# A change to a kernel

A Trainium2 kernel in raw Bass. Each change is traced through the code before it is run; then its result is given, and at the end why.

## The inputs

From the reference program:

~~~python
D_MODEL = 1024
BATCH = 1
SEQ = 256
DEPTH = 2
HGRN_HEADS = 4
HGRN_DIM = 128
HGRN_WIDTH = HGRN_HEADS * HGRN_DIM
RET_HEADS = 4
RET_DIM = 128
RET_WIDTH = RET_HEADS * RET_DIM
SWA_Q_HEADS = 8
SWA_KV_HEADS = 2
SWA_DIM = 64
SWA_Q_WIDTH = SWA_Q_HEADS * SWA_DIM
SWA_KV_WIDTH = SWA_KV_HEADS * SWA_DIM
WINDOW = 128
SWA_BLOCK = 128
N_BRANCHES = 3
CHUNK = 64
ROPE_THETA = 10000.0
N_MEM = 256
X_HEADS = 4
X_DIM = D_MODEL // X_HEADS
PEER_HEADS = 8
PEER_N_KEYS = 128
PEER_N_EXPERTS = PEER_N_KEYS * PEER_N_KEYS
PEER_TOPK = 16
PEER_QDIM = 256
PEER_HALF = PEER_QDIM // 2
PEER_TOK_BLOCK = 128
EPS = 1e-6
NEG_BIG = -1e30
TINY = 1e-30
IN_SIZES = (HGRN_WIDTH,) * 4 + (RET_WIDTH,) * 4 + (SWA_Q_WIDTH, SWA_KV_WIDTH, SWA_KV_WIDTH, N_BRANCHES * D_MODEL)
IN_COLS = int(sum(IN_SIZES))
IN_SPLITS = tuple(int(c) for c in np.cumsum(IN_SIZES)[:-1])
kernel_name = 'hybrid_hgrn2_retnet_swa_peer'
_drawn_inputs = setup_inputs
def setup_inputs(seed: int = 0) -> dict:
    key = jax.random.key(seed)
    ks = jax.random.split(key, 24)
    f32 = jnp.float32
    nrm = lambda k, shape, scale: jax.random.normal(k, shape, f32) * scale
    gain = lambda k, shape: 1.0 + 0.02 * jax.random.normal(k, shape, f32)
    offset = jax.random.randint(ks[2], (BATCH, 1), 0, 4096, dtype=jnp.int32)
    positions = offset + jnp.arange(SEQ, dtype=jnp.int32)[None, :]
    return {
        'x': nrm(ks[0], (BATCH, SEQ, D_MODEL), 1.0),
        'mem': nrm(ks[1], (BATCH, N_MEM, D_MODEL), 1.0),
        'positions': positions,
        'ln_mix': gain(ks[3], (DEPTH, D_MODEL)),
        'w_in': nrm(ks[4], (DEPTH, D_MODEL, IN_COLS), D_MODEL ** -0.5),
        'lb_param': nrm(ks[5], (DEPTH, HGRN_WIDTH), 1.0),
        'hgrn_norm': gain(ks[6], (DEPTH, HGRN_WIDTH)),
        'swa_sinks': nrm(ks[7], (DEPTH, SWA_Q_HEADS), 0.5),
        'w_br_hgrn': nrm(ks[8], (DEPTH, HGRN_WIDTH, D_MODEL), HGRN_WIDTH ** -0.5),
        'w_br_ret': nrm(ks[9], (DEPTH, RET_WIDTH, D_MODEL), RET_WIDTH ** -0.5),
        'w_br_swa': nrm(ks[10], (DEPTH, SWA_Q_WIDTH, D_MODEL), SWA_Q_WIDTH ** -0.5),
        'w_out': nrm(ks[11], (DEPTH, D_MODEL, D_MODEL), D_MODEL ** -0.5),
        'ln_xq': gain(ks[12], (DEPTH, D_MODEL)),
        'ln_xkv': gain(ks[13], (DEPTH, D_MODEL)),
        'w_xq': nrm(ks[14], (DEPTH, D_MODEL, D_MODEL), D_MODEL ** -0.5),
        'w_xk': nrm(ks[15], (DEPTH, D_MODEL, D_MODEL), D_MODEL ** -0.5),
        'w_xv': nrm(ks[16], (DEPTH, D_MODEL, D_MODEL), D_MODEL ** -0.5),
        'w_xo': nrm(ks[17], (DEPTH, D_MODEL, D_MODEL), D_MODEL ** -0.5),
        'ln_ffn': gain(ks[18], (DEPTH, D_MODEL)),
        'peer_wq': nrm(ks[19], (DEPTH, D_MODEL, PEER_HEADS * PEER_QDIM), D_MODEL ** -0.5),
        'peer_keys': nrm(ks[20], (DEPTH, 2, PEER_HEADS, PEER_N_KEYS, PEER_HALF), PEER_HALF ** -0.5),
        'peer_u': nrm(ks[21], (DEPTH, PEER_N_EXPERTS, D_MODEL), D_MODEL ** -0.5),
        'peer_v': nrm(ks[22], (DEPTH, PEER_N_EXPERTS, D_MODEL), PEER_HEADS ** -0.5),
        'ln_final': gain(ks[23], (D_MODEL,)),
    }
def setup_inputs(seed=0):
    import zlib
    import numpy as np
    out = dict(_drawn_inputs(seed))
    spreads = {}
    factors = {'swa_sinks': 4.165, 'ln_xq': 3.651, 'ln_xkv': 3.042, 'ln_final': 2.904}
    for name, (base, spread) in spreads.items():
        noise = np.random.default_rng([zlib.crc32(name.encode()), seed]).standard_normal(out[name].shape)
        drawn = base * np.exp(spread * noise) if base else spread * noise
        out[name] = jnp.asarray(drawn.astype(out[name].dtype))
    for name, factor in factors.items():
        out[name] = (out[name] * factor).astype(out[name].dtype)
    return out
~~~

## The kernel

This version passes the check below. Parts that the changes do not touch are left out, as marked.

~~~python
from contextlib import ExitStack
import numpy as np
import concourse.bass as bass
from concourse import mybir
ALU = mybir.AluOpType
ACT = mybir.ActivationFunctionType
AX = mybir.AxisListType
F32 = mybir.dt.float32
F32R = mybir.dt.float32r
BF16 = mybir.dt.bfloat16
I32 = mybir.dt.int32
U32 = mybir.dt.uint32
P = 128
# ... lines 14 to 16 left out
NT = T // P
DEPTH = 2
EPS = 1e-6
TINY = 1e-30
NEG_BIG = -1e30
HEADS = 4
SWA_DIM = 64
N_MEM = 256
XH = 4
PH = 8
# ... lines 27 to 33 stand in the diff
BATCHES = T // BATCH
# ... lines 35 to 41 stand in the diff
G_BR0, G_LATE, G_BR1, G_BR2 = 15, 16, 17, 18
G_BR = (G_BR0, G_BR1, G_BR2)
G_OUT, G_XK, G_XQ, G_XV, G_XO = 19, 21, 23, 25, 27
G_WQ = 29
G_AHEAD = 33
G_MAIN = G_AHEAD + AHEAD // SLOTS
N_MAIN = (NK - AHEAD) // 2
G_TAIL = G_MAIN + N_MAIN
N_TAIL = AHEAD // SLOTS
GROUPS = G_TAIL + N_TAIL
# ... lines 52 to 60 left out
def lay_constants():
# ... lines 62 to 67 left out
    def rotation(dim):
        r = np.zeros((P, P), f)
# ... lines 70 to 77 left out
    decay = np.zeros((P, HEADS, 3 * P))
# ... lines 79 to 83 left out
    level = np.zeros((P, 7, P), np.int32)
    for i, m in enumerate(LEVELS[1:8]):
        level[:, i] = (s // (2 * m) == t // (2 * m)) & ((s // m) % 2 == 0) & ((t // m) % 2 == 1)
    window = np.zeros((P, 3 * P), f)
# ... lines 88 to 94 left out
def build(nc, a):
    ctx = ExitStack()
    with ctx:
        def sb(name, shape, dt=F32):
            return ctx.enter_context(nc.sbuf_tensor(name, shape, dt))
        sems = {}
        def sem(name):
            if name not in sems:
                sems[name] = ctx.enter_context(nc.semaphore(name))
            return sems[name]
        x = sb("x", [P, KC, T])
        ring = sb("ring", [P, SLOTS, D])
# ... lines 107 to 113 stand in the diff
        iota_f = sb("iota_f", [P, P])
        ones = sb("ones", [P, P])
        zeros = sb("zeros", [P, P], BF16)
        smalls = sb("smalls", [P, DEPTH, 44])
        small = sb("small", [P, 44])
        gains = {"mix": 0, "xq": 8, "xkv": 16, "ffn": 24}
        hgain = small[:, 32:36]
        sink = small[:, 36:44]
        lower_all = sb("lower_all", [P, DEPTH, HEADS])
        low = sb("low", [P, HEADS])
        oml = sb("oml", [P, HEADS])
        gfin = sb("gfin", [P, KC])
        eps = sb("eps", [P, 1])
        rinv = sb("rinv", [P, T])
        minv = sb("minv", [P, N_MEM])
        negm = sb("negm", [P, 8])
        mx = sb("mx", [P, 8])
        rsum = sb("rsum", [P, 8])
        esink = sb("esink", [P, 8])
        arena = sb("arena", [P, 27392])
        def part(at, *shape, dt=F32, of=arena):
            n = int(np.prod(shape)) // (2 if dt is BF16 else 1)
            v = of[:, at:at + n]
            if of is arena and dt is not F32:
                v = v.bitcast(dt)
            if len(shape) == 1:
                return v
            names = "abcd"[:len(shape)]
            return v.rearrange(f"p ({' '.join(names)}) -> p {' '.join(names)}",
                               **{k: n for k, n in zip(names, shape)})
# ... lines 144 to 147 left out
        rv = part(4608, NT, 512)
# ... lines 149 to 152 left out
        hi = part(9728, NT, 512)
# ... lines 154 to 156 left out
        wv = part(14336, NT, P)
# ... lines 158 to 189 left out
        xv = part(18688, NT, D)
        keys = part(20736, 2 * PH, NK)
        actv = part(0, AHEAD, T)
        kscore = part(10240, 2, NT, SLOTS, NK)
        pq = part(14336, 2 * SLOTS, T)
        cand = part(16640, PH, TOPK * TOPK)
        candw = part(18688, PH, TOPK * TOPK)
        hot = part(20736, P, TOPK, dt=BF16)
        cidx = part(21760, PH, TOPK, dt=U32)
        cij = part(21888, 2, P, dt=U32)
        cijb = part(22144, 2, P, dt=BF16)
        cbest = part(22272, NT, PH, TOPK)
        gsum = part(22528, NT, PH)
        work = part(22784, NT, SLOTS, NK)
        best = part(23808, NT, PH, 2, TOPK)
        idx = part(24320, NT, PH, 2, TOPK, dt=U32)
        idxb = part(24832, NT, PH, 2, TOPK, dt=BF16)
        sel = part(25088, NT, 3, P)
# ... lines 208 to 215 stand in the diff
        branch_r = [part(0, 3, HEADS, T, of=o_r), part(3072, 3, HEADS, T, of=o_r)]
        mn_r = [part(0, KC, N_MEM, of=o_r), part(2048, KC, N_MEM, of=o_r)]
        xo_r = mn_r
        hr = [h_r[:, 0], h_r[:, 1]]
        gated_r = [part(0, 2, T, of=o_r), part(512, 2, T, of=o_r)]
        bank = ctx.enter_context(nc.psum_tensor("banks", [P, 8, 512], F32))
        four = bank[:, 0:4, :]
        def pview(b, banks, pattern, **k):
            return bank[:, b:b + banks, :].rearrange("p b n -> p (b n)").rearrange(pattern, **k)
        def tile_out(n):
# ... lines 226 to 232 stand in the diff
            return ap.unsqueeze(axis).to_broadcast(s)
        def loaded(eng, g, s):
            eng.wait_ge(sem(f"slot{s}_loaded"), (g + 1) * 16)
        def used(eng, g, s):
            eng.wait_ge(sem(f"slot{s}_used"), g + 2)
        block = ctx.enter_context(nc.Block())
        @block.sync
        def _(sp):
            for dst, src in ((x[:, :, :], a["x"]), (mem, a["mem"]), (smalls[:, :, :], a["small"]),
                             (lbp, a["lb"]), (gfin[:, :], a["gfin"]), (freq[:, :], a["c_freq"]), (ident[:, :], a["c_ident"]), (iota_f[:, :], a["c_iota"])):
                sp.dma_start(dst, src).then_inc(sem("consts"), 16)
            def load(g, s):
                sp.dma_start(ring[:, s, :], a["stream"][bass.ds(g * SLOTS + s, 1)].rearrange("a p n -> (a p) n")
                             ).then_inc(sem(f"slot{s}_loaded"), 16)
# ... lines 247 to 251 left out
            with sp.Fori(0, DEPTH) as l:
                def gate_tile(j, parity):
                    sp.wait_ge(sem("multiplied"), l * NK + j * GB - GB)
                    sp.dma_start(gate_tiles[:, parity], a["gates"][:, :, bass.ds(j * GB, GB), :].rearrange("c p b t -> p c b t")
                                 ).then_inc(sem(f"gate{parity}_loaded"), 16)
                def refills(g, slots=range(SLOTS)):
                    for s in slots:
                        refill(l * GROUPS + g, s)
                with sp.Fori(1, G_MAIN + 1) as g:
                    refills(g)
                for parity in range(2):
                    sp.wait_ge(sem(f"gates_kept{parity}"), l * 128 + 144)
                sp.dma_start(gate_tiles[:, 0], a["gates"][:, :, 0:GB, :].rearrange("c p b t -> p c b t")
                             ).then_inc(sem("gate0_loaded"), 16)
                refills(G_MAIN + 1)
                sp.dma_start(gate_tiles[:, 1], a["gates"][:, :, GB:2 * GB, :].rearrange("c p b t -> p c b t")
                             ).then_inc(sem("gate1_loaded"), 16)
                with sp.Fori(0, N_MAIN // 8 - 1) as i:
                    for r in range(2):
                        for k in range(4):
                            refills(G_MAIN + 2 + 4 * r + k + i * 8)
# ... lines 273 to 275 left out
                gate_tile(N_MAIN // 4, 0)
                for k in range(2, -1, -1):
                    refills(G_TAIL - k)
                with sp.Fori(0, N_TAIL // 4 - 1) as i:
                    for r in range(2):
                        refills(G_TAIL + 1 + r * 2 + i * 4, (0, 1))
                        gate_tile(N_MAIN // 4 + 1 + r + i * 2, 1 - r)
                        refills(G_TAIL + 1 + r * 2 + i * 4, (2, 3))
                        refills(G_TAIL + 2 + r * 2 + i * 4)
                refills(GROUPS - 3, (0, 1))
                gate_tile(NK // GB - 1, 1)
                refills(GROUPS - 3, (2, 3))
                refills(GROUPS - 2)
                refills(GROUPS - 1)
                refills(GROUPS)
# ... lines 291 to 294 left out
        @block.gpsimd
        def _(pool):
            def low_part(g, s):
                pool.wait_ge(sem(f"high{s}"), g + 1)
                pool.tensor_tensor(w_lo[:, s, :], ring[:, s, :], w_hi[:, s, :], ALU.subtract
                                   ).then_inc(sem(f"low{s}"), 1)
# ... lines 301 to 311 stand in the diff
        def _(pe):
            pe.wait_ge(sem("consts"), N_CONST)
            pe.wait_ge(sem("setup_dve"), 2)
            pe.sem_inc(sem("spread"), 2)
            for s in range(SLOTS):
                pe.sem_inc(sem(f"slot{s}_used"), 1)
            def rms_sums(src, chunks, ready, at, out):
                pe.wait_ge(ready, at)
# ... lines 320 to 323 left out
            def rms_pairs(at):
                for k in range(KC):
                    if k % 2 == 0:
                        pe.wait_ge(sem("squared"), at + k // 2 + 1)
                    m = pe.matmul(bank[:, 6, 0:T], ones[:, :], square[:, k, :], start=(k == 0), stop=(k == KC - 1))
                m.then_inc(sem("summed"), 1)
            with pe.Fori(0, DEPTH) as l:
                def ev(name, n=1, per=1):
                    pe.wait_ge(sem(name), l * per + n)
                def settle():
                    pe.sem_inc(sem("pe_settled"), 1)
                def wait_tile(g, s):
                    pe.wait_ge(sem(f"low{s}"), l * GROUPS + g + 1)
# ... lines 337 to 356 left out
                def token_pair(g, s, n, src):
                    wait_tile(g, s)
                    wait_tile(g, s + 1)
                    for t in range(NT):
# ... lines 361 to 372 left out
                def groups(g0, count, n0, tile, src):
                    settle()
                    with pe.Fori(0, count) as i:
                        group(g0 + i, n0 + i * SLOTS, tile, src)
                rms_pairs(l * SQUARES)
                with pe.Fori(0, 2) as i:
# ... lines 379 to 429 left out
                def window_turn(half):
                    ev("win_probs", half + 1, 2)
                    for j in range(4):
                        for n in range(3):
                            m = pe.transpose(bank[:, j, n * P:(n + 1) * P], wp[:, j, n * P:(n + 1) * P], ident[:, :])
# ... lines 435 to 461 left out
                def level(i, left=left, right=right):
                    ev("level_ready", i + 1, 9)
                    for j in range(HEADS * NT):
# ... lines 465 to 503 left out
                settle()
                with pe.Fori(0, 2) as i:
# ... lines 506 to 515 left out
                for hd in range(XH):
                    all_free(T_XQ + 2 * hd + 2)
                    for t in range(NT):
# ... lines 519 to 522 left out
                settle()
                with pe.Fori(0, 2) as i:
# ... lines 525 to 527 left out
                for hd in range(XH):
                    for t in range(NT):
                        for c in range(2):
                            m = pe.transpose(xt[:, hd, c, t * P:(t + 1) * P],
                                             xp[:, hd * 2 + t, c * P:(c + 1) * P], ident[:, :])
# ... lines 533 to 542 left out
                def square_sum(k):
                    pe.wait_ge(sem("squared"), l * SQUARES + 5 + k + 1)
                    return pe.matmul(bank[:, 6, 0:T], ones[:, :],
                                     square[:, k, :] if isinstance(k, int) else
                                     square[:, bass.ds(k, 1), :].rearrange("p a t -> p (a t)"),
                                     start=False, stop=True, skip_group_check=True)
                pe.matmul(bank[:, 6, 0:T], zeros[:, :], bc(zeros[:, :], 1, 2), start=True, stop=True)
                with pe.Fori(0, 2) as i:
# ... lines 551 to 556 left out
                def key_scores(i, r):
                    pe.wait_ge(sem("bank_free"), l * TILES + T_WQ + (i * 2 + r + 1) * SLOTS + 2)
                    pe.wait_ge(sem("keys_out"), l * 4 + i * 2 + r + 1)
                    for t in range(NT):
                        for k in range(SLOTS):
                            m = pe.matmul(bank[:, 2 * r + t, k * P:(k + 1) * P],
                                          pq[:, r * SLOTS + k, t * P:(t + 1) * P],
                                          keys[:, bass.ds((i * 2 + r) * SLOTS + k, 1), :].rearrange("p a n -> p (a n)"),
# ... lines 565 to 567 left out
                settle()
                with pe.Fori(0, 2) as i:
# ... lines 570 to 576 left out
                def up(g, s, b, parity):
                    wait_tile(g, s)
                    pe.wait_ge(sem("up_free"), l * NK + b + 1)
                    for k in range(KC):
                        m = product3(tile_out(parity), weights(s, k), [v[:, k, :] for v in hr], k == 0, k == KC - 1)
                    m.then_inc(sem(f"slot{s}_used"), 1)
                def up_group(i):
                    for s in range(SLOTS):
                        up(G_AHEAD + i, s, i * SLOTS + s, s)
# ... lines 586 to 599 stand in the diff
                    for t in range(BATCH):
# ... lines 601 to 616 stand in the diff
                    for t in range(NT):
                        for u, v in ((0, 0), (1, 0), (0, 1)):
                            for half in range(2):
                                m = pe.matmul(bank[:, 2 * t + half, :], gated_r[v][:, parity, t * P:(t + 1) * P],
                                              (w_hi, w_lo)[u][:, s, half * 512:(half + 1) * 512],
                                              start=False, stop=True, skip_group_check=True)
                    m.then_inc(sem(f"slot{s}_used"), 1)
                settle()
                with pe.Fori(0, N_MAIN) as i:
                    for r in range(2):
                        up(G_MAIN + i, 2 * r, AHEAD + i * 2 + r, r)
                        down(G_MAIN + i, 2 * r + 1, i * 2 + r, r)
                settle()
                with pe.Fori(0, N_TAIL) as i:
                    for s in range(SLOTS):
                        down(G_TAIL + i, s, NK - AHEAD + i * SLOTS + s, s % 2)
                pe.wait_ge(sem("up_free"), l * NK + NK + 2)
                for t in range(NT):
                    ev(f"y_out{t}")
                    for k in range(KC):
                        m = pe.transpose(bank[:, 4 + k // 2, (k % 2) * T + t * P:(k % 2) * T + (t + 1) * P],
                                         y_rows[:, t, k * P:(k + 1) * P], ident[:, :])
# ... lines 639 to 642 left out
        def _(act):
# ... lines 644 to 661 left out
            for parity in range(2):
                act.sem_inc(sem(f"gates_kept{parity}"), 16)
# ... lines 664 to 671 left out
            with act.Fori(0, DEPTH) as l:
                def ev(name, n=1, per=1):
                    act.wait_ge(sem(name), l * per + n)
                def copied(n):
                    act.wait_ge(sem("bank_free"), l * TILES + n + 2)
                def split_next(g, s):
                    used(act, l * GROUPS + g, s)
                    high_part(l * GROUPS + g + 1, s)
                def parts(src, dst, made, at, per, done):
                    ev(made, at, per)
# ... lines 682 to 692 left out
                def evac(g, s, dst):
                    used(act, l * GROUPS + g, s)
                    act.activation(dst, tile_out(s).rearrange("p (a t) -> p a t", a=dst.shape[1]), ACT.Copy
                                   ).then_inc(sem("bank_free"), 1)
                    high_part(l * GROUPS + g + 1, s)
# ... lines 698 to 700 left out
                def evac_groups(g0, count, out):
                    with act.Fori(0, count) as i:
# ... lines 703 to 706 left out
                def by_feature(dst):
                    return lambda n: dst[:, bass.ds(n, 1), :]
                def evac_pair(g, s, pair, dst, cols=2 * P):
                    ev("token_half", pair + 1, PAIRS)
                    act.activation(dst(0), tile_out(0)[:, 0:cols], ACT.Copy).then_inc(sem("bank_free"), 1)
                    used(act, l * GROUPS + g, s)
                    act.activation(dst(1), tile_out(1)[:, 0:cols], ACT.Copy).then_inc(sem("bank_free"), 1)
                    act.sem_inc(sem(f"slot{s + 1}_used"), 1)
                    high_part(l * GROUPS + g + 1, s)
                    high_part(l * GROUPS + g + 1, s + 1)
                def evac_tokens(g, pair, dst, n0=0):
                    for s in (0, 2):
                        evac_pair(g, s, pair + s // 2,
                                  lambda t: dst[:, t, bass.ds((n0 + s) * P, 2 * P)])
# ... lines 721 to 844 left out
                act.dma_start(keys, a["keys"][bass.ds(l, 1)].rearrange("a p g n -> (a p) g n")
# ... lines 846 to 853 left out
                with act.Fori(0, 2) as i:
# ... lines 855 to 869 left out
                with act.Fori(0, 2) as i:
# ... lines 871 to 881 left out
                def gelu(g, s, parity, slot):
                    used(act, l * GROUPS + g, s)
                    act.activation(actv[:, slot, :] if isinstance(slot, int) else
                                   actv[:, bass.ds(slot, 1), :].rearrange("p a t -> p (a t)"),
                                   tile_out(parity), ACT.Gelu).then_inc(sem("up_free"), 1)
                    high_part(l * GROUPS + g + 1, s)
                def gelu_group(i):
                    for s in range(SLOTS):
                        gelu(G_AHEAD + i, s, s, i * SLOTS + s)
                with act.Fori(0, 10) as i:
                    gelu_group(i)
                ev("keys_read", 6, 4)
                with act.Fori(10, PURE) as i:
                    gelu_group(i)
# ... lines 896 to 904 stand in the diff
                    act.activation(chunk[:, :, at:at + BATCH],
                                   bank[:, 6 + parity, :].rearrange("p (t b) -> p b t", t=BATCH), ACT.Copy
                                   ).then_inc(sem("spread_free"), 1)
                per_chunk = CHUNK // BATCH
                with act.Fori(0, MIXED) as i:
                    for q in range(WOVEN):
                        for j in batches_of(q):
                            kept = sem(f"gates_kept{j // per_chunk % 2}")
                            chunk = stage[:, j // per_chunk % 2]
                            if j % per_chunk == 0:
                                act.wait_ge(kept, l * 128 + i * 64 + j // per_chunk // 2 * 16 + 16)
                            spread_out(i * (BATCHES // MIXED) + j, j % 2, chunk, j % per_chunk * BATCH)
                            if j % per_chunk == per_chunk - 1:
# ... lines 918 to 926 stand in the diff
                                   ).then_inc(sem("gated_high"), 1)
                gated_high(0, 0)
                with act.Fori(0, N_MAIN) as i:
                    for r in range(2):
                        gated_high(i * 2 + r + 1, 1 - r)
                        gelu(G_MAIN + i, 2 * r, r, TURN + i * 2 + r)
                        split_next(G_MAIN + i, 2 * r + 1)
                def tail(i, last):
                    for s in range(SLOTS):
                        if not (last and s == SLOTS - 1):
                            gated_high(NK - AHEAD + i * SLOTS + s + 1, (s + 1) % 2)
                        split_next(G_TAIL + i, s)
                with act.Fori(0, N_TAIL - 1) as i:
# ... lines 940 to 946 left out
        def _(dve):
            chained = [0]
            def link(ins):
                chained[0] += 1
                ins.then_inc(sem("setup_chain"), 1)
                dve.wait_ge(sem("setup_chain"), chained[0])
            dve.sem_inc(sem("x_ready"), 1)
            dve.memset(eps[:, :], EPS)
            dve.memset(zeros[:, :], 0.0)
            dve.memset(ones[:, :], 1.0).then_inc(sem("setup_dve"), 1)
            dve.wait_ge(sem("consts"), N_CONST)
            dve.tensor_copy(iota[:, :], iota_f[:, :]).then_inc(sem("setup_dve"), 1)
# ... lines 959 to 967 left out
            for d in range(1, DEPTH):
                link(dve.tensor_tensor(top, top, lbp[:, d, :], ALU.add))
            link(dve.reciprocal(top, top))
            for d in range(DEPTH):
                link(dve.tensor_tensor(lbp[:, d, :], lbp[:, d, :], top, ALU.mult))
            link(dve.tensor_copy(lower_all[:, 0, :], lbp[:, 0, :]))
            for d in range(1, DEPTH):
                link(dve.tensor_tensor(lower_all[:, d, :], lower_all[:, d - 1, :], lbp[:, d, :], ALU.add))
# ... lines 976 to 978 left out
            link(dve.reciprocal(minv[:, :], minv[:, :]))
            def scaled(n, gain, done, then=None):
                dve.wait_ge(sem("rooted"), n + 1)
                dve.reciprocal(rinv[:, :], rinv[:, :]).then_inc(sem("inverted"), 1)
                dve.wait_ge(sem("inverted"), n + 1)
                for k in range(KC):
                    dve.scalar_tensor_tensor(h[:, k, :], x[:, k, :], gain[:, k:k + 1], rinv[:, :],
                                             ALU.mult, ALU.mult).then_inc(sem(done), 1)
# ... lines 987 to 990 left out
            with dve.Fori(0, DEPTH) as l:
                chained = [0]
                def link(ins):
                    chained[0] += 1
                    ins.then_inc(sem("chain"), 1)
                    dve.wait_ge(sem("chain"), l * CHAIN + chained[0])
                def ev(name, n=1, per=1):
                    dve.wait_ge(sem(name), l * per + n)
                def settle():
                    dve.sem_inc(sem("settled"), 1)
                def out_of_banks(n):
                    dve.wait_ge(sem("bank_free"), l * TILES + n + 2)
                def low_of(dst, src, hi, high, at, per, done):
                    ev(high, at, per)
# ... lines 1005 to 1009 left out
                link(dve.tensor_copy(small[:, :], smalls[:, bass.ds(l, 1), :].rearrange("p a n -> p (a n)")))
                link(dve.tensor_copy(low[:, :], lower_all[:, bass.ds(l, 1), :].rearrange("p a n -> p (a n)")))
                link(dve.tensor_scalar(oml[:, :], low[:, :], -1.0, 1.0, ALU.mult, ALU.add))
# ... lines 1013 to 1022 left out
                for n in range(2):
                    link(dve.tensor_scalar(ang, posf, freq[:, n:n + 1], None, ALU.mult))
                    for dst, quarter in ((sinb, 0.0), (cosb, 0.25)):
                        link(dve.tensor_scalar(turn, ang, 1 / two_pi, quarter, ALU.mult, ALU.add))
                        link(dve.tensor_scalar(turn, turn, magic, None, ALU.add))
                        link(dve.tensor_scalar(turn, turn, magic, None, ALU.subtract))
                        link(dve.scalar_tensor_tensor(red, turn, -c1, ang, ALU.mult, ALU.add))
                        link(dve.scalar_tensor_tensor(red, turn, -c2, red, ALU.mult, ALU.add))
                        link(dve.scalar_tensor_tensor(red, turn, -c3, red, ALU.mult, ALU.add))
                        link(dve.tensor_scalar(red, red, quarter * two_pi, pi, ALU.add, ALU.min))
                        dve.tensor_scalar(dst[:, n, :], red, -pi, None, ALU.max).then_inc(sem("angles"), 1)
                        ev("angles", 2 * n + (1 if quarter == 0 else 2), 4)
                def rope(dst, rotated, tmp, n, tiles):
                    link(dve.tensor_tensor(tmp, rotated, bc(sinb[:, n, :], 1, tiles), ALU.mult))
                    link(dve.tensor_tensor(dst, dst, bc(cosb[:, n, :], 1, tiles), ALU.mult))
                    return dve.tensor_tensor(dst, dst, tmp, ALU.add)
# ... lines 1039 to 1045 left out
                link(dve.tensor_tensor(rgs, rgs, rg, ALU.mult))
# ... lines 1047 to 1049 left out
                dve.tensor_tensor(st, bank[:, 0:4, 0:3 * P], decay, ALU.mult).then_inc(sem("ret_decayed"), 1)
# ... lines 1051 to 1054 left out
                link(dve.reciprocal(rrms, rrms))
                link(dve.tensor_tensor(rrms, rrms, pview(6, 2, "p (h t) -> p h t", h=HEADS), ALU.mult))
                dve.tensor_tensor(rrms, rrms, rgs, ALU.mult).then_inc(sem("ret_out"), 1)
# ... lines 1058 to 1064 left out
                def window_softmax(half, between=None):
                    ev("win_scored", half + 1, 2)
                    link(dve.scalar_tensor_tensor(wp, bank[:, 0:4, 0:3 * P], SWA_DIM ** -0.5, bc(window, 1, 4),
                                                  ALU.mult, ALU.add))
                    link(dve.tensor_reduce(mx2[:, :, 0], wp[:, :, 0:P], AX.X, ALU.max))
                    link(dve.tensor_reduce(mx2[:, :, 1], wp[:, :, P:3 * P], AX.X, ALU.max))
                    sk = bc(sink[:, half * 4:half * 4 + 4], 2, 2)
                    link(dve.tensor_tensor(mx2, mx2, sk, ALU.max))
                    link(dve.tensor_tensor(esink[:, :].rearrange("p (j t) -> p j t", t=2), sk, mx2, ALU.subtract))
                    dve.tensor_scalar(negm[:, :], mx[:, :], -1.0, None, ALU.mult).then_inc(sem("win_max"), 1)
# ... lines 1075 to 1094 left out
                dve.scalar_tensor_tensor(cum, small_f, 1.0, cum, ALU.max, ALU.mult).then_inc(sem("forget"), 1)
                dve.sem_inc(sem("level_ready"), 1)
                def log_sums():
                    ev("log_forget")
                    link(dve.scalar_tensor_tensor(cum, small_f, float(-60 * np.log(2.0) / 2.0 ** 60), cum,
                                                  ALU.mult, ALU.add))
# ... lines 1101 to 1104 left out
                def span_of(m):
                    c = halves(cum, m)
                    dve.tensor_tensor(halves(span, m)[:, :, 0, :], bc(c[:, :, 0, m - 1], 2, m), c[:, :, 0, :],
                                      ALU.subtract).then_inc(sem("span_ready"), 1)
                def take_level(i):
                    ev("level_scored", i + 1, 9)
                    if i == 0:
                        return dve.tensor_tensor(st2, scored, bc(bc(ident[:, :], 1, 2), 1, HEADS), ALU.mult)
                    settle()
                    return dve.copy_predicated(st2, bc(bc(level_mask[:, i - 1, :], 1, 2), 1, HEADS), scored)
# ... lines 1115 to 1121 left out
                for i, m in enumerate(LEVELS):
# ... lines 1123 to 1127 left out
                    dve.tensor_tensor(halves(left, m)[:, :, 0, :], halves(kin, m)[:, :, 0, :],
                                      halves(span, m)[:, :, 0, :], ALU.mult)
                    link(dve.tensor_tensor(halves(right, m)[:, :, 1, :], halves(qin, m)[:, :, 1, :],
                                           halves(span, m)[:, :, 1, :], ALU.mult))
                    dve.sem_inc(sem("level_ready"), 1)
                    if i < 8:
                        c = halves(cum, m)
                        link(dve.tensor_tensor(c[:, :, 1, :], c[:, :, 1, :], bc(c[:, :, 0, m - 1], 2, m), ALU.add))
# ... lines 1136 to 1140 left out
                def gate_branch(b, tiles=range(SLOTS)):
                    g0 = GATES_OF[b]
                    ev("gates_ready", b + 1, 3)
                    for s in tiles:
                        used(dve, l * GROUPS + G_BR[b], s)
# ... lines 1146 to 1148 left out
                        if b == 0:
                            dve.tensor_tensor(o, y, g, ALU.mult).then_inc(sem("bank_free"), 1)
                        else:
                            dve.tensor_tensor(g, y, g, ALU.mult).then_inc(sem("bank_free"), 1)
# ... lines 1153 to 1155 left out
                            dve.tensor_tensor(o, o, g, ALU.add).then_inc(sem("mixed_ready"), 1)
# ... lines 1157 to 1160 left out
                link(dve.tensor_tensor(hgs, hgs, hg, ALU.mult))
                for hd in range(HEADS):
                    ins = dve.tensor_scalar(hgs[:, hd, :], hgs[:, hd, :], hgain[:, hd:hd + 1], None, ALU.mult)
# ... lines 1164 to 1166 left out
                link(dve.tensor_tensor(summed, summed, hgs, ALU.mult))
                ev("hgrn_rooted")
                link(dve.reciprocal(rinv[:, :], rinv[:, :]))
                dve.tensor_tensor(hgo, summed, bc(rinv[:, :], 1, HEADS), ALU.mult).then_inc(sem("hgrn_out"), 1)
# ... lines 1171 to 1176 left out
                settle()
                for k in range(KC):
                    dve.scalar_tensor_tensor(mem[:, k, :], mem[:, k, :], gain["xkv"][:, k:k + 1], minv[:, :],
                                             ALU.mult, ALU.mult).then_inc(sem("mn_made"), 1)
                    used(dve, l * GROUPS + G_OUT + k // SLOTS, k % SLOTS)
                    dve.tensor_tensor(x[:, k, :], x[:, k, :], tile_out(k), ALU.add).then_inc(sem("bank_free"), 1)
# ... lines 1183 to 1187 left out
                def add_tiles(g0, n0):
                    with dve.Fori(0, 2) as i:
                        for s in range(SLOTS):
                            used(dve, l * GROUPS + g0 + i, s)
                            o = x[:, bass.ds(i * SLOTS + s, 1), :].rearrange("p a t -> p (a t)")
                            dve.tensor_tensor(o, o, tile_out(s), ALU.add).then_inc(sem("bank_free"), 1)
# ... lines 1194 to 1197 left out
                link(dve.tensor_reduce(mx[:, :], four.rearrange("p b (c m) -> p (b c) m", c=2), AX.X, ALU.max))
                dve.tensor_scalar(negm[:, :], mx[:, :], -(2 * P) ** -0.5, None, ALU.mult).then_inc(sem("x_max"), 1)
                ev("x_exp", 8, 8)
                link(dve.reciprocal(rsum[:, :], rsum[:, :]))
                dve.tensor_tensor(xp, xp, bc(rsum[:, :], 2, N_MEM), ALU.mult).then_inc(sem("x_probs"), 1)
# ... lines 1203 to 1206 left out
                settle()
                add_tiles(G_XO, T_XO)
                normalised(2, gain["ffn"])
                def top16(rows, read=None):
# ... lines 1211 to 1214 left out
                    settle()
                    every(lambda vals, ids, data, work: dve.max(out=vals[:, 0:8], in_=data))
                    settle()
# ... lines 1218 to 1223 left out
                    settle()
                    every(lambda vals, ids, data, work: dve.max(out=vals[:, 8:16], in_=work))
                    settle()
                    every(lambda vals, ids, data, work: dve.max_index(ids[:, 8:16], vals[:, 8:16], work))
                for q in range(4):
                    ev("keys_out", q + 3, 4)
                    top16([(best[:, t, 2 * q + k // 2, k % 2, :], idx[:, t, 2 * q + k // 2, k % 2, :],
                            kscore[:, q % 2, t, k, :], work[:, t, k, :]) for t in range(NT) for k in range(SLOTS)],
                          "keys_read")
                for t in range(NT):
                    link(dve.tensor_copy(idxb[:, t], idx[:, t]))
                    link(dve.tensor_tensor(cand.rearrange("p h (i j) -> p h i j", i=TOPK),
                                           bc(best[:, t, :, 0, :], 3, TOPK), bc(best[:, t, :, 1, :], 2, TOPK), ALU.add))
                    top16([(cbest[:, t, hd], cidx[:, hd], cand[:, hd], candw[:, hd]) for hd in range(PH)])
                    link(dve.tensor_copy(gsum[:, t], cbest[:, t, :, 0]))
                    dve.tensor_tensor(cbest[:, t], cbest[:, t], bc(gsum[:, t], 2, TOPK), ALU.subtract
                                      ).then_inc(sem("cand_max"), 1)
                    cflat = cidx.rearrange("p h k -> p (h k)")
                    dve.tensor_single_scalar(cij[:, 0, :], cflat, 4, ALU.logical_shift_right)
                    link(dve.tensor_single_scalar(cij[:, 1, :], cflat, 15, ALU.bitwise_and))
                    link(dve.tensor_copy(cijb, cij))
                    for side in range(2):
                        link(dve.tensor_tensor(hot, bc(cijb[:, side, :], 2, TOPK), bc(iota[:, 0:TOPK], 1, P), ALU.is_equal))
# ... lines 1247 to 1264 stand in the diff
                def low_part(g, s):
                    dve.wait_ge(sem(f"high{s}"), l * GROUPS + g + 1)
                    dve.tensor_tensor(w_lo[:, s, :], ring[:, s, :], w_hi[:, s, :], ALU.subtract
# ... lines 1268 to 1277 stand in the diff
                    if not (isinstance(m, int) and m == 0):
                        dve.wait_ge(sem("gated"), l * NK + m)
                    dve.tensor_tensor(product.rearrange("p (c t) -> p c t", c=CHUNKS),
                                      a3.rearrange("p (c t) -> p c t", c=CHUNKS), gate_tiles[:, parity, :, b, :], ALU.mult
                                      ).then_inc(sem("multiplied"), 1)
                def gated_low(m, parity):
                    dve.wait_ge(sem("gated_high"), l * NK + m + 1)
# ... lines 1285 to 1292 stand in the diff
                low_part(G_MAIN, 1)
                dve.wait_ge(sem("up_free"), l * NK + AHEAD + 2)
                ev("gate0_loaded", 16, 128)
                multiply(0, TURN, 0, 0)
                gated_low(0, 0)
                def main(i, last):
                    for r in range(16):
                        n, g = i * 16 + r, G_MAIN + i * 8 + r // 2
                        used(dve, l * GROUPS + g - 1 + r % 2, 3 - 2 * (r % 2))
                        if r % 8 == 7:
                            dve.wait_ge(sem(f"gate{1 - r // 8}_loaded"), l * 128 + i * 16 + 16 * (1 + r // 8))
                        multiply(n + 1, 0 if last and r == 15 else TURN + n + 1, (r + 1) // 8 % 2, (r + 1) % 8)
                        low_part(g + r % 2, 2 - 2 * (r % 2))
                        gated_low(n + 1, (r + 1) % 2)
                        low_part(g + r % 2, 3 - 2 * (r % 2))
                with dve.Fori(0, N_MAIN // 8 - 1) as i:
                    main(i, False)
                main(N_MAIN // 8 - 1, True)
                settle()
                low_part(G_TAIL, 2)
                def tail(i, last):
                    for r in range(16):
                        s, g = r % 4, G_TAIL + i * 4 + r // 4
                        n = NK - AHEAD + i * 16 + r
                        if not (last and r == 15):
# ... lines 1318 to 1324 stand in the diff
                            low_part(g, 3)
                        elif not (last and r > 12):
                            low_part(g + 1, s - 1)
                with dve.Fori(0, N_TAIL // 4 - 1) as i:
                    tail(i, False)
                tail(N_TAIL // 4 - 1, True)
                for s in range(SLOTS):
                    used(dve, l * GROUPS + GROUPS - 1, s)
                dve.tensor_copy(y_rows[:, 1, :], bank[:, 2:4, :].rearrange("p b n -> p (b n)")).then_inc(sem("y_out1"), 1)
                for b in range(4):
                    ev("y_turned", b + 1, 4)
                    o = x[:, 2 * b:2 * b + 2, :]
                    ins = dve.tensor_tensor(o, o, bank[:, 4 + b, :].rearrange("p (c t) -> p c t", c=2), ALU.add)
# ... lines 1338 to 1340 left out
def kernel(x, mem, positions, ln_mix, w_in, lb_param, hgrn_norm, swa_sinks, w_br_hgrn, w_br_ret, w_br_swa, w_out,
# ... lines 1342 to 1351 left out
    stream = np.empty(((DEPTH * GROUPS + 1) * SLOTS, P, D), f)
    keys = np.empty((DEPTH, P, 2 * PH, NK), f)
    pair = np.concatenate([np.r_[j * SWA_DIM:(j + 1) * SWA_DIM, (j + 4) * SWA_DIM:(j + 5) * SWA_DIM] for j in range(4)])
    for l in range(DEPTH):
        out = stream[l * GROUPS * SLOTS:(l + 1) * GROUPS * SLOTS]
# ... lines 1357 to 1362 left out
        for g, part in ((G_RQ, rq), (G_RK, rk), (G_RV, rv), (G_RG, rg), (G_SQ, sq[:, pair]), (G_HF, hf), (G_HQ, hq),
                        (G_HI, hi), (G_HG, hg), (G_GATE, gl[:, :late]), (G_LATE, gl[:, late:]), (G_XK, w_xk[l]), (G_XV, w_xv[l]), (G_OUT, w_out[l]),
                        (G_XQ, w_xq[l]), (G_XO, w_xo[l]), (G_WQ, peer_wq[l])):
            put(g, tiles(np.asarray(part)))
        for s, part in enumerate((sv, sv, sk, sk)):
            put(G_SKV, tiles(part), s)
        for b, part in enumerate((w_br_ret[l], np.asarray(w_br_swa[l])[pair], w_br_hgrn[l])):
            t = tiles(np.asarray(part)).reshape(4, 2, P, 512).transpose(0, 2, 1, 3).reshape(4, P, D)
            put(G_BR[b], t)
        keys[l] = np.asarray(peer_keys[l]).transpose(3, 1, 0, 2).reshape(P, 2 * PH, NK)
        u = np.asarray(peer_u[l]).reshape(NK, NK, KC, P).transpose(1, 3, 2, 0).reshape(NK, P, D)
        v = np.asarray(peer_v[l]).reshape(NK, NK, D).transpose(1, 0, 2)
        put(G_AHEAD, np.roll(u[:AHEAD], TURN, axis=0))
        m = out[G_MAIN * SLOTS:G_TAIL * SLOTS].reshape(N_MAIN, SLOTS, P, D)
        m[:, 0::2] = u[AHEAD:].reshape(N_MAIN, 2, P, D)
        m[:, 1::2] = v[:NK - AHEAD].reshape(N_MAIN, 2, P, D)
        put(G_TAIL, v[NK - AHEAD:])
    stream[DEPTH * GROUPS * SLOTS:] = stream[:SLOTS]
# ... lines 1381 to 1397 left out
    aps["gates"] = nc.dram_tensor("gates_dram", (CHUNKS, P, NK, CHUNK), F32, kind="Internal").ap()
# ... lines 1399 to 1403 left out
~~~

## The check

Each version is built for the chip and then run in the instruction-level simulator with its race detector on. The run must end, and the outputs must be finite and agree with the reference within bounds. A version can fail by a data race, a semaphore race, a deadlock, NaN or inf, wrong values, a read of memory that it has not written, or a refusal by the build. The simulator fills memory that was never written with NaN and refuses most reads of bytes that still belong to an earlier tile.

## Change 1, to the kernel above

~~~diff
--- before.py
+++ after.py
@@ -27,7 +27,7 @@
 TOPK = 16
 NK = 128
 SLOTS = 4
-AHEAD = 80
+AHEAD = 96
 BATCH = 4
 CHUNK = 16
 CHUNKS = T // CHUNK
@@ -35,7 +35,8 @@
 GB = 8
 PURE = 12
 MIXED = 2
-WOVEN = 12
+ALONE = PURE * SLOTS + 2
+WOVEN = 20
 TURN = 2 * AHEAD - NK
 G_RQ, G_RK, G_RV, G_RG, G_SQ, G_SKV, G_HF, G_HQ, G_HI, G_HG = range(10)
 G_GATE = 10
@@ -107,7 +108,9 @@
         w_hi = sb("w_hi", [P, SLOTS, D], F32R)
         w_lo = sb("w_lo", [P, SLOTS, D], F32R)
         h_r = sb("h_r", [P, 2, KC, T], F32R)
-        o_r = sb("o_r", [P, 6144], F32R)
+        with nc.sbuf_tensor("o_r", [P, 6144], F32R) as o_r:
+            pass
+        o_f = sb("o_f", [P, 6144])
         freq = sb("freq", [P, 2])
         ident = sb("ident", [P, P])
         iota = sb("iota", [P, P], BF16)
@@ -208,8 +211,8 @@
         selT = part(26624, 3, T)
         one1 = part(24576, 2, BATCH, P)
         one2 = part(25600, 2, BATCH, P)
-        stage = part(20480, 2, NK, CHUNK)
-        gate_tiles = part(20480, 2, CHUNKS, GB, CHUNK)
+        stage = part(1024, 2, NK, CHUNK, of=o_f)
+        gate_tiles = part(1024, 2, CHUNKS, GB, CHUNK, of=o_f)
         y_rows = part(0, NT, D)
         product = part(24576, T)
         lbp = part(P, DEPTH, HEADS)
@@ -226,7 +229,7 @@
             return bank[:, 4 + n % 2, 0:T]
         def batches_of(q):
             n = BATCHES // MIXED
-            return range(q * n // WOVEN, (q + 1) * n // WOVEN)
+            return range(min(n, q * n // (WOVEN - 2)), min(n, (q + 1) * n // (WOVEN - 2)))
         def bc(ap, axis, n):
             s = list(ap.shape)
             s.insert(axis, n)
@@ -301,11 +304,9 @@
             for s in range(SLOTS):
                 low_part(0, s)
             with pool.Fori(0, DEPTH) as l:
-                with pool.Fori(1, G_AHEAD + PURE) as g:
+                with pool.Fori(1, G_AHEAD + PURE + 1) as g:
                     for s in range(SLOTS):
                         low_part(l * GROUPS + g, s)
-                low_part(l * GROUPS + G_AHEAD + PURE, 0)
-                low_part(l * GROUPS + G_AHEAD + PURE, 1)
                 for s in range(SLOTS):
                     low_part(l * GROUPS + GROUPS, s)
         @block.tensor
@@ -586,14 +587,15 @@
                 settle()
                 with pe.Fori(0, PURE) as i:
                     up_group(i)
-                ev("selected", NT, NT)
-                for t in range(NT):
+                def selection_turn(t):
+                    ev("selected", t + 1, NT)
                     for n in range(3):
-                        m = pe.transpose(bank[:, 6 + t, n * P:(n + 1) * P], sel[:, t, n, :], ident[:, :])
+                        m = pe.transpose(bank[:, t, n * P:(n + 1) * P], sel[:, t, n, :], ident[:, :])
                     m.then_inc(sem("sel_turned"), 1)
                 ev("keys_out", 6, 4)
-                for b in range(4):
-                    pe.matmul(bank[:, b, :], zeros[:, :], bc(zeros[:, :], 1, 4), start=True, stop=True)
+                for t in range(NT):
+                    up(G_AHEAD + PURE, t, PURE * SLOTS + t, t)
+                    selection_turn(t)
                 def spread(j, parity):
                     pe.wait_ge(sem("hot_ready"), l * BATCHES + j + 1)
                     pe.wait_ge(sem("spread_free"), l * BATCHES + j + 1)
@@ -601,16 +603,18 @@
                         m = pe.matmul(bank[:, 6 + parity, t * P:(t + 1) * P], one1[:, parity, t, :], one2[:, parity, t, :],
                                       start=True, stop=True)
                     m.then_inc(sem("spread"), 1)
-                ev("sel_turned_out", 2, 2)
                 settle()
                 with pe.Fori(0, MIXED) as i:
                     for q in range(WOVEN):
                         for j in batches_of(q):
                             spread(i * (BATCHES // MIXED) + j, j % 2)
-                        up(G_AHEAD + PURE + q // SLOTS + i * (WOVEN // SLOTS), q % SLOTS, PURE * SLOTS + q + i * WOVEN, q)
-                settle()
-                with pe.Fori(PURE + MIXED * WOVEN // SLOTS, AHEAD // SLOTS) as i:
-                    up_group(i)
+                        up(G_AHEAD + PURE + (q + 2) // SLOTS + i * (WOVEN // SLOTS), (q + 2) % SLOTS,
+                           ALONE + q + i * WOVEN, q)
+                ev("sel_turned_out", 2, 2)
+                for b in range(4):
+                    pe.matmul(bank[:, b, :], zeros[:, :], bc(zeros[:, :], 1, 4), start=True, stop=True)
+                for q in range(ALONE + MIXED * WOVEN, AHEAD):
+                    up(G_AHEAD + q // SLOTS, q % SLOTS, q, q)
                 def down(g, s, n, parity):
                     wait_tile(g, s)
                     pe.wait_ge(sem("gated"), l * NK + n + 1)
@@ -896,9 +900,10 @@
                 ev("cand_max", NT, NT)
                 act.activation(cbest, cbest, ACT.Exp).then_inc(sem("cand_exp"), 1)
                 for t in range(NT):
+                    gelu(G_AHEAD + PURE, t, t, PURE * SLOTS + t)
                     ev("sel_turned", t + 1, 2)
                     act.activation(selT[:, :, t * P:(t + 1) * P],
-                                   bank[:, 6 + t, 0:3 * P].rearrange("p (a t) -> p a t", a=3),
+                                   bank[:, t, 0:3 * P].rearrange("p (a t) -> p a t", a=3),
                                    ACT.Copy).then_inc(sem("sel_turned_out"), 1)
                 def spread_out(j, parity, chunk, at):
                     act.wait_ge(sem("spread"), l * BATCHES + j + 3)
@@ -918,9 +923,10 @@
                                 act.wait_ge(sem("spread_free"), l * BATCHES + i * (BATCHES // MIXED) + j + 3)
                                 act.dma_start(a["gates"][bass.ds(i * (CHUNKS // MIXED) + j // per_chunk, 1)].rearrange(
                                     "c p b t -> (c p) b t"), chunk).then_inc(kept, 16)
-                        gelu(G_AHEAD + PURE + q // SLOTS + i * (WOVEN // SLOTS), q % SLOTS, q, PURE * SLOTS + q + i * WOVEN)
-                with act.Fori(PURE + MIXED * WOVEN // SLOTS, AHEAD // SLOTS) as i:
-                    gelu_group(i)
+                        gelu(G_AHEAD + PURE + (q + 2) // SLOTS + i * (WOVEN // SLOTS), (q + 2) % SLOTS, q,
+                             ALONE + q + i * WOVEN)
+                for q in range(ALONE + MIXED * WOVEN, AHEAD):
+                    gelu(G_AHEAD + q // SLOTS, q % SLOTS, q, q)
                 def gated_high(m, parity):
                     act.wait_ge(sem("multiplied"), l * NK + m + 1)
                     act.activation(gated_r[0][:, parity, :], product, ACT.Copy
@@ -1247,18 +1253,19 @@
                         hot4 = hot.rearrange("p (h k) i -> p h k i", h=PH)
                         link(dve.tensor_tensor(hot4, hot4, bc(idxb[:, t, :, side, :], 2, TOPK), ALU.mult))
                         link(dve.tensor_reduce(sel[:, t, side, :], hot, AX.X, ALU.add))
-                ev("cand_exp")
-                link(dve.tensor_reduce(gsum, cbest, AX.X, ALU.add))
-                link(dve.reciprocal(gsum, gsum))
-                for t in range(NT):
-                    dve.tensor_tensor(sel[:, t, 2, :].rearrange("p (h k) -> p h k", h=PH), cbest[:, t],
-                                      bc(gsum[:, t], 2, TOPK), ALU.mult).then_inc(sem("selected"), 1)
-                ev("sel_turned_out", 2, 2)
+                        if t == NT - 1:
+                            if side == 0:
+                                ev("cand_exp")
+                                link(dve.tensor_reduce(gsum, cbest, AX.X, ALU.add))
+                                link(dve.reciprocal(gsum, gsum))
+                            dve.tensor_tensor(sel[:, side, 2, :].rearrange("p (h k) -> p h k", h=PH), cbest[:, side],
+                                              bc(gsum[:, side], 2, TOPK), ALU.mult).then_inc(sem("selected"), 1)
                 def one_hots(j, parity):
                     dve.wait_ge(sem("spread"), l * BATCHES + j + 1)
+                    dve.tensor_tensor(one1[:, parity], bc(iota_f[:, :], 1, BATCH),
+                                      bc(selT[:, 0, bass.ds(j * BATCH, BATCH)], 2, P), ALU.is_equal)
                     for t in range(BATCH):
                         at = bass.ds(j * BATCH + t, 1)
-                        dve.tensor_scalar(one1[:, parity, t, :], iota_f[:, :], selT[:, 0, at], None, ALU.is_equal)
                         ins = dve.tensor_scalar(one2[:, parity, t, :], iota_f[:, :], selT[:, 1, at], selT[:, 2, at],
                                                 ALU.is_equal, ALU.mult)
                     ins.then_inc(sem("hot_ready"), 1)
@@ -1268,10 +1275,11 @@
                                       ).then_inc(sem(f"low{s}"), 1)
                 settle()
                 with dve.Fori(0, MIXED) as i:
+                    dve.wait_ge(sem("sel_turned_out"), l * NT + i + 1)
                     for q in range(WOVEN):
                         for j in batches_of(q):
                             one_hots(i * (BATCHES // MIXED) + j, j % 2)
-                        low_part(G_AHEAD + PURE + (q + 2) // SLOTS + i * (WOVEN // SLOTS), (q + 2) % SLOTS)
+                        low_part(G_AHEAD + PURE + 1 + q // SLOTS + i * (WOVEN // SLOTS), q % SLOTS)
                 def multiply(m, slot, parity, b):
                     a3 = actv[:, slot, :] if isinstance(slot, int) else \
                         actv[:, bass.ds(slot, 1), :].rearrange("p a t -> p (a t)")
@@ -1285,8 +1293,6 @@
                     dve.tensor_tensor(gated_r[1][:, parity, :], product, gated_r[0][:, parity, :],
                                       ALU.subtract).then_inc(sem("gated"), 1)
                 settle()
-                low_part(G_MAIN - 2, 2)
-                low_part(G_MAIN - 2, 3)
                 for s in range(SLOTS):
                     low_part(G_MAIN - 1, s)
                 low_part(G_MAIN, 0)
@@ -1318,7 +1324,7 @@
                             used(dve, l * GROUPS + g - (s == 0), (s - 1) % 4)
                             dve.wait_ge(sem("up_free"), l * NK + n + 4)
                             if r % 8 == 7:
-                                dve.wait_ge(sem(f"gate{1 - r // 8}_loaded"), l * 128 + 48 + i * 16 + 16 * (1 + r // 8))
+                                dve.wait_ge(sem(f"gate{1 - r // 8}_loaded"), l * 128 + N_MAIN * 2 + i * 16 + 16 * (1 + r // 8))
                             multiply(n + 1, i * 16 + r + 1, (r + 1) // 8 % 2, (r + 1) % 8)
                             gated_low(n + 1, (r + 1) % 2)
                         if s == 0:
~~~

### Trace

1. The hunks in order:
   - Constants: AHEAD 80→96, ALONE = 50, WOVEN 12→20. Derived: TURN 64, G_MAIN 57, N_MAIN 16, G_TAIL 73, N_TAIL 24, GROUPS 97.
   - `o_r` is opened and closed, then `o_f` of the same size is allocated.
   - `stage` and `gate_tiles` move from arena 20480 to `o_f` 1024.
   - `batches_of` divides by WOVEN - 2 = 18.
   - Pool makes all four low parts of group 45.
   - PE: selection transposes move from banks 6, 7 to banks 0, 1, interleaved with `up` of tiles 48 and 49. The bank clear moves after the woven loop, and the rest of the tiles are listed by q.
   - ACT: `gelu` of tiles 48 and 49 goes between the selection copies, and the remaining gelus are re-indexed.
   - DVE: the weight row of `sel` is written per side at t = 1. The wait `sel_turned_out` 2 is replaced by one wait per woven iteration. `one1` is made by one tensor_tensor, and low parts are re-indexed.
   - DVE: two low parts go, and the tail gate wait uses N_MAIN * 2.

2. Counts of tiles. The first 48 tiles are groups 33 to 44, and 48 and 49 are group 45 slots 0 and 1. Woven tiles are 50 + q + 20i, so i = 0 covers 50 to 69 and i = 1 covers 70 to 89; the list covers 90 to 95. For q = 0, i = 0 the group is 45 + 2//4 = 45, slot 2; for q = 19, i = 1 it is 45 + 5 + 5 = 55, slot 1, which is tile 89. PE and ACT agree.

3. Low parts. Pool covers up to `G_AHEAD + PURE + 1` exclusive, that is group 45. DVE in the woven loop makes group 46 + q//4 + 5i, slot q % 4: groups 46 to 55. Then `low_part(G_MAIN - 1, s)` makes group 56. Nothing is skipped or made twice. At turn q DVE needs the high part of tile 52 + q, which ACT makes after `gelu` of tile 48 + q. That gelu precedes turn q's tile, so no cycle shows.

4. Batches: n = 32. q = 0 gives range(0, 1), q = 1 gives range(1, 3), q = 17 gives range(30, 32), and q = 18 and 19 give range(32, 32), empty. Every j from 0 to 31 occurs once on all three engines.

5. Gate waits. Main uses 32 experts, four blocks, two on each parity, and its last wait is gate 0 at 16 + 16 * 2 = 48, the third load there. The tail's first wait, r = 7, is gate 1 at 32 + 16 = 48, its third load (block 5). The last waited tail value is for i = 5, r = 7: 32 + 80 + 16 = 128, the eighth load. The constant 48 of the old code was 24 * 2, so the replacement agrees. Lines 273 to 275 are left out; the loop ends at group 59 + 7 = 66 and `refills(G_TAIL - k)` starts at 71, leaving 67 to 70 to those lines.

6. `o_f`. `gated_r` takes elements 0 to 1023 and `stage` takes 2 * 128 * 16 = 4096 from 1024, ending at 5120 of 6144. If the freed bytes are reused, `o_f` aliases `o_r` at equal size and total space does not grow; the allocator's choice is not printed. `xo_r` also lies there, but PE's queries, later top-16 and `hot_ready` separate its reads from `stage` writes. No conflict appears.

7. `actv` now ends at 96 * 256 = 24576, exactly where `one1`/`product` start. In the woven loop i = 0 the last slot, 69, ends at 17920: this covers `kscore`, `pq` and part of `cand`. DVE finished with `cand` before any `hot_ready`, and the gelu of slot 65 comes after `spread_out` waits that follow `hot_ready`. i = 1 covers 17920 to 23040, including `hot` and `cbest`, also finished by DVE before its loop. Clean.

8. Overlay of `sel` with the one-hots, whose guard was changed. `sel = part(25088, NT, 3, P)` spans 25088 to 25856:
   - `sel[:, 0]` is 25088 to 25472, and `sel[:, 1]` is 25472 to 25856.
   - `sel[:, 1, 1]` is 25600 to 25728, and `sel[:, 1, 2]` is 25728 to 25856.
   - `one2 = part(25600, 2, BATCH, P)` has parity 0 at 25600 to 26112, so its t = 0 row is `sel[:, 1, 1]` and its t = 1 row is `sel[:, 1, 2]`.
   - `one1` parity 1 is 25088 to 25600, over `sel[:, 0]` and `sel[:, 1, 0]`.

   So `one_hots(0, 0)` writes two of the three rows that `selection_turn(1)` transposes. The old wait `ev("sel_turned_out", 2, 2)` on DVE held this back until both transposes had been read and copied out.

9. Does another wait order them? DVE now has `dve.wait_ge(sem("sel_turned_out"), l * NT + i + 1)`: for l = 0, i = 0 the value is 1. ACT raises it to 1 after `ev("sel_turned", 1, 2)`, which PE raises after `selection_turn(0)`. On PE the sequence is up(48), turn(0), up(49), turn(1). So value 1 says that turn(0) is complete, and nothing about turn(1).

   The next DVE wait is `sem("spread") >= l * BATCHES + j + 1` = 1, and `pe.sem_inc(sem("spread"), 2)` at setup already gives 2. For l = 1 it needs 65 and the 64 spreads of layer 0 give 66, so it passes too. `settle()` is only an increment. `batches_of(0)` holds j = 0, so the write precedes the first `low_part` wait of the loop.

10. Does PE order it from its side? `selection_turn(1)` waits `selected` 2, raised by DVE before the loop; that orders the write of `sel` before the read, not the read before the overwrite. After turn(0), PE must still do up(49), with `m = product3(tile_out(parity), weights(s, k), ...)` over eight k, before it transposes `sel[:, 1]`. ACT meanwhile needs one copy out of bank 0, and then DVE is released. The overwrite may well land before the transpose. The Trainium skill says on the architecture page that engines run in parallel and synchronize only through semaphores, so no queue order helps.

11. `selT` itself: i = 0 uses columns j * 4 up to 127, the half t = 0, while ACT later writes columns 128 to 255; these are disjoint. The half-by-half wait is therefore right for `selT`, and fails only for the `sel` bytes beneath `one2` and `one1`. For j = 1 `one1` parity 1 also covers `sel[:, 1, 0]`, with `spread` needing 2, already met.

12. Banks 0 and 1: PE waits `ev("keys_out", 6, 4)` before using them, and clears them only after `ev("sel_turned_out", 2, 2)`. The ACT read of bank t is thus closed off. Key scores cannot meet these transposes.

13. New operands. The broadcast compare for `one1` reads `iota_f` and a slice of `selT`, both SBUF, into [P, 4, 128]; shapes agree. `gsum` is still linked before its use, and the link count per layer is unchanged: two for `gsum`.

14. Weighing: counts, banks and the new buffers close. The unordered pair in steps 8 to 10 exists in each layer: PE's read of `sel[:, 1, 1]` and `sel[:, 1, 2]` against DVE's first `one2` write. The detector should report it whatever the timing; wrong values would follow only from it. The reuse of the closed `o_r` is a lesser risk. Forecast: a data race in SBUF.

Verdict before the run: it fails with a data race (chance of passing: 6 in 100).

### Result

The version failed with a data race.

~~~text
RaceCondition: Single-core race (core 0)
WRITE(arena) without proper synchronization with prior op READ(arena) which is PE instruction #4639, but this WRITE is only synchronized with PE instructions through #4613.
Prior Instruction I-5044 :  PE Matmult out=[dt.float32@banks_set+640:[[4096, 128], [1, 128]]] in=[dt.float32@ident_set:[[128, 128], [1, 128]], dt.float32@arena_set+25600:[[27392, 128], [1, 128]]] start_tensor_calc=True stop_tensor_calc=True is_transpose=True tile_size=(128, 128) tile_position=(0, 0) 
Current Instruction I-10119 : DVE TensorScalarPtr out=[dt.float32@arena_set+25600:[[27392, 128], [1, 128]]] in=[dt.float32@iota_f_set:[[128, 128], [1, 128]], dt.float32@arena_set:R[DVE_tmp_10124][[27392, 128], [1, 1]], dt.float32@arena_set:R[DVE_tmp_10130][[27392, 128], [1, 1]]] op0=AluOpType.is_equal reverse0=False op1=AluOpType.mult reverse1=False apply_transpose=False is_tensor_scalar_addr=False is_scalar_tensor_tensor=False is_tensor_tensor_scan=False negate_second_output=False 
~~~

## Trying a fix

Steps 8 to 10 found this: PE's transpose read of arena+25600 is `sel[:, 1, 1]` in `selection_turn(1)`, and DVE's write there is `one2` parity 0. Moving `sel` to unused `o_f` 5120 to 5888 separates `one1` too and keeps the half-by-half wait.

~~~diff
--- before.py
+++ after.py
@@ -208,5 +208,5 @@
         idx = part(24320, NT, PH, 2, TOPK, dt=U32)
         idxb = part(24832, NT, PH, 2, TOPK, dt=BF16)
-        sel = part(25088, NT, 3, P)
+        sel = part(5120, NT, 3, P, of=o_f)
         selT = part(26624, 3, T)
         one1 = part(24576, 2, BATCH, P)
~~~

`sel` needs 768 elements; `stage` and `gate_tiles` end at 5120 and `o_f` holds 6144, so no total grows. `xo_r` ends at 4096. `branch_r` does cover the new place, but its reads precede the output, attention and query tiles, and its next writes follow the whole expert pass. No one-hot now touches `sel`. The left over risk is the first use of the `o_r` bytes through `o_f`, or a fault in the woven or tail loops that the early stop hid. Chance of passing: 77 in 100.

The patched version passed the check.

The run confirms that `sel` at `o_f` 5120 clears this race, and that the early stop hid no second fault that the check can find; the patched version was not run on a chip. The patch cures the fault and gives up nothing of the change. A DVE wait for both turns before the loop would also close it, but would give up the halved wait. That the writes and reads of `branch_r` stay clear of `sel` at its new place rests partly on lines left out, and whether `o_f` takes the bytes of `o_r` rests on the allocator, which is not printed.

## Why change 1 failed

The deciding rule, from the architecture page of the Trainium skill, is that engines synchronize only through semaphores. Before the change DVE's `ev("sel_turned_out", 2, 2)` stood ahead of every `one_hots` and so protected `sel` as well as `selT`. A chip could transpose one-hot values as selected keys (not run), so the hazard is real.

The trace in hindsight. The forecast before the run was right. Steps 8 to 10 decided it and hold: the overlay, then `sel_turned_out` at value 1 saying nothing about turn 1. Step 7 errs in one place: the woven slots begin at 50 * 256 = 12800 and do not cover `kscore`, which ends at 12288; slots 40 to 47 cover it, behind ACT's `ev("keys_read", 6, 4)`. Step 6 rests on an allocator choice not printed, and step 5 on omitted refills for groups 67 to 70. The patched version keeps the closed `o_r` that step 14 calls a lesser risk and puts `sel` in the same space, so the check accepts that, which settles nothing about a chip.

To carry over. When a wait for all halves becomes a wait per half, check every buffer the old wait guarded, overlays in the same arena included, not only the buffer whose halves are now consumed separately.
